# A change to a kernel

A Trainium2 kernel in Tile. Each change is traced through the code before it is run; then its result is given, and at the end why.

## The inputs

From the reference program:

~~~python
D_MODEL = 1024
BATCH = 1
SEQ = 256
DEPTH = 1
N_ATTN_HEADS = 8
HEAD_DIM = 64
ATTN_WIDTH = N_ATTN_HEADS * HEAD_DIM
N_RG_BLOCKS = 8
RG_WIDTH = 512
RG_BLOCK = RG_WIDTH // N_RG_BLOCKS
MIX_WIDTH = ATTN_WIDTH + RG_WIDTH
IN_COLS = 3 * ATTN_WIDTH + 2 * RG_WIDTH
DILATED_PATTERNS = ((128, 1), (512, 4), (2048, 16))
BAND_BLOCK = 64
ROPE_THETA = 10000.0
CONV_WIDTH = 4
CONV_PAD_LEFT = 2
CONV_PAD_RIGHT = 1
RG_C = 8.0
N_MEM = 256
N_CROSS_HEADS = 4
CROSS_HEAD_DIM = 128
CROSS_WIDTH = N_CROSS_HEADS * CROSS_HEAD_DIM
D_FF = 4 * D_MODEL
NORM_EPS = 1e-6
NEG_BIG = -1e30
DEPTH_2 = 2
N_BRANCH = 4
BRANCH_WIDTH = 256
MLA_HEADS = 4
MLA_Q_LORA = 384
MLA_KV_LORA = 128
MLA_NOPE = 64
MLA_ROPE = 32
MLA_V = 64
FNET_GROUPS = 4
FNET_GROUP_DIM = 64
DIFF_HEADS = 4
DIFF_HEAD_DIM = 32
HGRN_HEADS = 4
HGRN_KEY_DIM = 64
HGRN_VAL_DIM = 64
HGRN_CHUNK = 64
D_FF_2 = -(-8 * D_MODEL // (3 * 256)) * 256
Q_BLOCK = 128
EPS = 1e-6
IN_TOTAL = sum(IN_WIDTHS)
_drawn_inputs = setup_inputs
def setup_inputs(seed=0):
    out = dict(first_inputs(seed))
    for name, value in second_inputs(seed + 1).items():
        if name != "x":
            out[name + "_2"] = value
    return out
def setup_inputs(seed=0):
    import zlib
    import numpy as np
    out = dict(_drawn_inputs(seed))
    spreads = {}
    factors = {'rg_a_b': 8.0,
     'rg_x_b': 8.0,
     'norm_cross_g': 8.0,
     'norm_mem_g': 4.862,
     'mla_g_qa_2': 8.0,
     'mla_g_kva_2': 8.0,
     'mla_g_qn_2': 8.0,
     'mla_g_kn_2': 8.0,
     'diff_g_qn_2': 8.0,
     'diff_g_kn_2': 8.0,
     'diff_lk2_2': 3.487,
     'diff_g_sub_2': 8.0,
     'hgrn_g_on_2': 7.758,
     'ln_ffn_2': 3.156}
    for name, (base, spread) in spreads.items():
        noise = np.random.default_rng([zlib.crc32(name.encode()), seed]).standard_normal(out[name].shape)
        drawn = base * np.exp(spread * noise) if base else spread * noise
        out[name] = jnp.asarray(drawn.astype(out[name].dtype))
    for name, factor in factors.items():
        out[name] = (out[name] * factor).astype(out[name].dtype)
    return out
~~~

## The kernel

This version passes the check below. Parts that the changes do not touch are left out, as marked.

~~~python
import math
from contextlib import ExitStack
import numpy as np
import concourse.bass as bass
import concourse.tile as tile
from concourse import mybir
F32 = mybir.dt.float32
F32R = mybir.dt.float32r
BF16 = mybir.dt.bfloat16
I32 = mybir.dt.int32
U8 = mybir.dt.uint8
AF = mybir.ActivationFunctionType
OP = mybir.AluOpType
AX = mybir.AxisListType.X
PSUM = bass.MemoryType.PSUM
T = 256
D = 1024
KD = D // 128
EPS = 1e-6
FF2 = 2816
TB = 8
LAYERS = 2
BRANCHES = (1, 0, 2, 3)
OUT_ORDER = (4, 5, 6, 7, 0, 1, 2, 3)
NL, NX = 3, 4
NW = 5
SB = 8
WARM = 36
G4, H2 = 16, 12
A0, A1 = 2, 4
X0, X1 = 1, 3
D0, D1 = 2, 4
M0, M1 = 1, 2
HA, HR, HM, HN = 200, 100, 100, 400
OFF = {}
_o = 0
for _n, _w in (("c_q", 384), ("c_kv", 128), ("k_rope", 32), ("fnet", 256), ("dq", 256), ("dk", 256),
               ("dv", 256), ("hq", 256), ("hi", 256), ("hff", 256), ("hfb", 256), ("hg", 256),
               ("gate", 4096)):
    OFF[_n] = (_o, _w)
    _o += _w
def _cols(name):
    o, w = OFF[name]
    return np.arange(o, o + w)
def _forget_cols():
    f, b = _cols("hff").reshape(4, 64), _cols("hfb").reshape(4, 64)
    return np.stack([f, b], 1).reshape(-1)
def _krope_cols():
    o, _ = OFF["k_rope"]
    t1, t2 = np.arange(o, o + 16), np.arange(o + 16, o + 32)
    return np.concatenate([t2, t1, t2, t1, t1, t2, t1, t2])
def plan():
    p = []
    r = np.arange
    def f(key, idx, cols, order=None):
        p.append((key, idx, cols, "F" if order is None else order))
    def t(key, idx, cols):
        p.append((key, idx, cols, "T"))
    t("w_in", (0,), 1536 + r(512))
    f("w_in", (0,), r(512))
    f("w_in", (0,), 512 + r(512))
    t("w_in", (0,), 1024 + r(512))
    f("w_in", (0,), 2048 + r(512))
    f("w_ck", (0,), r(512))
    f("w_out", (0,), r(1024), OUT_ORDER)
    f("w_cq", (0,), r(512))
    t("w_cv", (0,), r(512))
    f("w_co", (0,), r(1024))
    f("w_mlp_in", (0,), r(4096))
    f("w_mlp_out", (0,), r(1024))
    for l in range(LAYERS):
        f("w_in_2", (l,), _forget_cols())
        t("w_in_2", (l,), _cols("fnet"))
        for n in ("hq", "hg", "dq", "dk", "c_kv"):
            f("w_in_2", (l,), _cols(n))
        f("w_in_2", (l,), _krope_cols())
        f("w_in_2", (l,), _cols("c_q"))
        t("w_in_2", (l,), np.concatenate([_cols("hi"), _cols("dv")]))
        for n in BRANCHES:
            w = 1024 if n != BRANCHES[-1] else 256
            for o in range(0, 1024, w):
                f("w_in_2", (l,), _cols("gate")[n * 1024 + o:n * 1024 + o + w])
                f("w_branch_2", (l, n), o + r(w))
        f("w_out_2", (l,), r(1024))
        f("w_gate_up_2", (l,), np.concatenate(
            [np.concatenate([j * 128 + r(128), FF2 + j * 128 + r(128)]) for j in range(FF2 // 128)]))
        f("w_down_2", (l,), r(1024))
    return p
def stream_array(inp):
    tiles = []
    for key, idx, cols, kind in plan():
        w = np.asarray(inp[key])[idx][:, cols]
        k, n = w.shape
        w = w.reshape(k // 128, 128, n)
        if not isinstance(kind, str):
            w, kind = w[list(kind)], "F"
        if kind == "F":
            w = w.reshape(k // 128, 128, n // 128, 128).transpose(2, 0, 1, 3).reshape(-1, 128, 128)
        else:
            w = w.reshape(k // 128, 128, n // 128, 128).transpose(0, 2, 1, 3).reshape(-1, 128, 128)
        tiles.append(w)
    a = np.concatenate(tiles, axis=0)
    assert a.shape[0] % TB == 0, a.shape
    return np.ascontiguousarray(a.reshape(-1, TB, 128, 128).transpose(0, 2, 1, 3)).reshape(-1, 128, TB * 128)
class Cols:
    def __init__(self):
        self.at, self.parts, self.n = {}, [], 0
    def add(self, name, a):
        a = np.ascontiguousarray(a, dtype=np.float32).reshape(128, -1)
        self.at[name] = (self.n, a.shape[1])
        self.parts.append(a)
        self.n += a.shape[1]
    def array(self):
        return np.concatenate(self.parts, axis=1)
def fm(v):
    v = np.asarray(v)
    return np.moveaxis(v.reshape((v.shape[0] // 128, 128) + v.shape[1:]), 0, 1)
def rep(v, n):
    return np.tile(np.asarray(v), n)
def mla_rows(odd):
    plain = np.arange(64)
    a, b = 64 + np.arange(16), 80 + np.arange(16)
    return np.concatenate([a, b, b, a, plain] if odd else [plain, a, b, b, a])
def params(inp):
    c = Cols()
    for n in ("norm_mix_g", "norm_mem_g", "norm_cross_g", "norm_mlp_g"):
        c.add(n, fm(inp[n][0]))
    c.add("norm_final_g", fm(inp["norm_final_g"]))
    f32 = np.float32
    c.add("invf", np.tile((f32(10000.0) ** (-np.arange(32, dtype=f32) / f32(32))).astype(f32), 4))
    c.add("conv_w", fm(np.asarray(inp["conv_w"])[0].T))
    c.add("conv_b", fm(inp["conv_b"][0]))
    for n in ("rg_a_b", "rg_x_b", "rg_lambda"):
        c.add(n, fm(np.asarray(inp[n])[0].reshape(2, 512).T).transpose(0, 2, 1))
    for l in range(LAYERS):
        c.add(f"ln_mix{l}", fm(inp["ln_mix_2"][l]))
        c.add(f"ln_ffn{l}", fm(inp["ln_ffn_2"][l]))
        c.add(f"g_qa{l}", fm(inp["mla_g_qa_2"][l]))
        c.add(f"g_kva{l}", fm(inp["mla_g_kva_2"][l]))
        g = np.asarray(inp["mla_g_qn_2"][l])
        g = np.stack([g[mla_rows(0)], g[mla_rows(1)]], 1)
        c.add(f"mqg{l}", g)
        g = np.asarray(inp["mla_g_kn_2"][l])
        c.add(f"mkn{l}", np.concatenate([g[:64], g[:64]]))
        c.add(f"mkr{l}", np.concatenate([rep(np.concatenate([g[80:96], g[64:80]]), 2), rep(g[64:96], 2)]))
        for n, a in (("dgq", "diff_g_qn_2"), ("dgk", "diff_g_kn_2")):
# ... lines 147 to 154 left out
def small_weights(inp, l):
    uq = np.asarray(inp["mla_w_uq_2"][l])
    cols = np.concatenate([h * 96 + mla_rows(h % 2) for h in range(4)])
    uq = uq[:, cols].reshape(3, 128, 512).transpose(1, 0, 2).reshape(128, 1536)
    ukv = np.asarray(inp["mla_w_ukv_2"][l])
    kn = np.concatenate([h * 128 + np.arange(64) for h in range(4)])
    return np.concatenate([uq, ukv[:, kn], ukv[:, kn + 64]], axis=1)
def gate_blocks(inp):
    a = [np.asarray(inp[n])[0].reshape(2, 4, 2, 64, 64) for n in ("rg_a_w", "rg_x_w")]
    a = np.stack(a, 0)
    return np.ascontiguousarray(a.transpose(3, 4, 0, 1, 2, 5)).reshape(2, 64, 16, 64)
def constants():
# ... lines 167 to 169 left out
    c.add("sgn", np.tile(np.repeat([-1.0, 1.0], 32), 2))
    c.add("ssum", np.tile(np.eye(64), (2, 2)))
# ... lines 172 to 210 left out
def masks():
    s = np.arange(128)
    m = np.zeros((128, 7, 128))
    for li in range(7):
        b = 1 << li
        m[:, li] = (s[:, None] // (2 * b) == s[None] // (2 * b)) & (s[:, None] // b != s[None] // b)
    return m.reshape(128, 7 * 128).astype(np.uint8)
def bc(ap, shape):
    return ap.to_broadcast(shape)
class Kern:
    def __init__(self, ctx, tc, a, pcols, ccols, depth=5, ahead=2):
# ... lines 222 to 225 left out
        pool = lambda n, b, **k: ctx.enter_context(tc.tile_pool(name=n, bufs=b, **k))
# ... lines 227 to 248 left out
    def g4(self, name, dt=F32, shape=None):
        return self.gp.tile(shape or [128, 4, T], dt, name=name, tag="g4", bufs=G4)
    def small(self, name, n, dt=F32):
        return self.sp.tile([128, 16], dt, name=name, tag="small", bufs=24)[:, :n]
    def ps(self, name):
        return self.px.tile([128, 512], F32, name=name, tag="px")
    def pso(self, name):
        return self.po.tile([128, 512], F32, name=name, tag="po")
    def psl(self, name):
        return self.pl.tile([128, 512], F32, name=name, tag="pl")
    def C(self, name):
        o, n = self.cc.at[name]
        return self.ct[:, o:o + n]
    def G(self, name):
        o, n = self.pc.at[name]
        return self.pt[:, o:o + n]
    def _dma(self):
        if self.nd >= self.nblk:
            return
        w = self.wp.tile([128, TB * 128], F32, name="w", tag="w", bufs=NW)
# ... lines 269 to 278 left out
    def _split(self):
# ... lines 280 to 286 left out
        hi = self.wp.tile([128, SB * 128], F32R, name="whi", tag="whi", bufs=4)[:, :size * 128]
        lo = self.wp.tile([128, SB * 128], F32R, name="wlo", tag="wlo", bufs=4)[:, :size * 128]
# ... lines 289 to 292 left out
    def wtile(self, n=1):
        t0, size = self.parts[self.pi]
        while self.ns < min(self.pi + 1 + self.ahead, len(self.parts)):
            self._split()
        o = self.ti - t0
        assert o + n <= size
        hi, lo = self.blk_split[self.pi]
        self.ti += n
        if o + n == size:
            self.blk_split.pop(self.pi)
            self.pi += 1
        return hi[:, o * 128:(o + n) * 128], lo[:, o * 128:(o + n) * 128]
    def segment(self, key, idx, ncols, kind):
        assert self.plan[self.seg] == (key, idx, ncols, kind), (self.plan[self.seg], key, idx, ncols, kind)
        self.seg += 1
    def mm3(self, out, wh, wl, xh, xl, first, last, shared=False):
        mm = self.nc.tensor.matmul
        mm(out, wh, xh, start=first, stop=False, skip_group_check=shared)
        mm(out, wh, xl, start=False, stop=False, skip_group_check=shared)
        mm(out, wl, xh, start=False, stop=last, skip_group_check=shared)
    def split(self, hi, lo, src, scale=1.0):
        nc = self.nc
        nc.scalar.activation(hi, src, AF.Copy, scale=scale)
        if isinstance(scale, float) and scale == 1.0:
            nc.vector.tensor_tensor(lo, src, hi.bitcast(F32), op=OP.subtract)
        else:
            nc.vector.scalar_tensor_tensor(lo, src, scale, hi.bitcast(F32), op0=OP.mult, op1=OP.subtract)
    def rpow(self, name, src, n, mul, add):
        v = self.small("v", n)
        self.nc.vector.tensor_scalar(v, src, mul, add, op0=OP.mult, op1=OP.add)
        r = self.small(name, n)
        self.last_pow = self.nc.gpsimd.tensor_tensor(r, v, self.mhalf[:, :n], op=OP.pow)
        return r
    def bcast(self, r, cols, name):
        out = self.ps(name).rearrange("p (c t) -> p c t", t=T)
        for i, s in enumerate(cols):
            for h in range(2):
                x = r[:, h, s]
                n = x.shape[1]
                if n == 1:
                    src = x.to_broadcast([128, 128])
                else:
                    src = self.sp.tile([128, n, 128 // n], F32, name="rep", tag="rep", bufs=4)
                    self.nc.vector.tensor_copy(src, x.rearrange("p (n o) -> p n o", o=1)
                                               .to_broadcast([128, n, 128 // n]))
                    src = src.rearrange("p n o -> p (n o)")
                self.nc.tensor.transpose(out[:, i, h * 128:h * 128 + 128], src, self.C("ident"))
        return out
    def token_sums(self, ps, squares):
        for h in range(2):
            for i, (s, e) in enumerate(squares):
                self.nc.tensor.matmul(ps[:, h], s[:, h * 128:h * 128 + 128], e,
                                      start=(i == 0), stop=(i == len(squares) - 1))
class Norm:
    def __init__(self, K, n=KD, eng=None):
        self.K, self.n, self.k, self.filled = K, n, 0, 0
        self.eng = eng or K.nc.vector
        self.acc = None
    def square(self, src, scale=None):
        K = self.K
        n = src.shape[1]
        o = self.filled % 2
        if o == 0:
            self.sq = K.h2("sq")
        assert o + n <= 2
        if scale is None:
            K.nc.scalar.activation(self.sq[:, o:o + n], src, AF.Square)
        else:
            for c in range(n):
                K.nc.scalar.activation(self.sq[:, o + c], src[:, c], AF.Square, scale=scale[:, c:c + 1])
        self.filled += n
        if self.filled % 2 == 0:
            sq = self.sq
            K.defer(lambda: self.add(sq))
    def add(self, sq):
        K = self.K
        self.k += 2
        if self.acc is None:
            self.acc = sq
        else:
            self.eng.tensor_tensor(self.acc, self.acc, sq, op=OP.add)
        if self.k == self.n:
            a = self.acc
            self.eng.tensor_tensor(a[:, 0], a[:, 0], a[:, 1], op=OP.add)
    def sums(self):
        K = self.K
        assert self.k == self.n
        st = K.ps("ss")[:, :2]
        K.token_sums(st.rearrange("p (h n) -> p h n", h=2), [(self.acc[:, 0], K.C("ones")[:, :1])])
        return st
    def spread(self, r, name):
        K = self.K
        p = K.bcast(r.rearrange("p (h n) -> p h n", h=2), [slice(0, 1)], name + "p")
        b = K.sp.tile([128, T], F32, name=name + "b", tag="rb", bufs=3)
        K.nc.scalar.activation(b, p[:, 0, :], AF.Copy)
        return b
def run(gen):
    for _ in gen:
        pass
def interleave(filler, gens):
    gens = list(gens)
    fill = iter(filler)
    more = True
    while more or gens:
        if more:
            more = next(fill, StopIteration) is not StopIteration
        gens = [g for g in gens if next(g, StopIteration) is not StopIteration]
def advance(gens):
    return [g for g in gens if next(g, StopIteration) is not StopIteration]
def urgent(tc, gen, offset):
    while True:
        with tc.high_priority(offset):
            if next(gen, StopIteration) is StopIteration:
                return
        yield
class Body(Kern):
    def h2(self, name, dt=F32):
        return self.gp.tile([128, 2, T], dt, name=name, tag="h2", bufs=H2)
    def own(self, name, shape=None):
        return self.gp.tile(shape or [128, 2, T], F32, name=name, tag=name, bufs=1)
    def defer(self, f, n=1):
        while len(self.deferred) <= n:
            self.deferred.append([])
        self.deferred[n].append(f)
    def tick(self):
        if self.deferred:
            for f in self.deferred.pop(0):
                f()
    def boundary(self):
        self.tick()
        self.flush()
    def flush(self):
        p, self.pend = self.pend, []
        for f, a in p:
            f(*a)
    def lin(self, key, idx, M, act, consume, K=KD, fine=False, half=False, m0=0):
        self.segment(key, idx, M * 128, "F")
        for m in range(0, M, 2):
            n = min(2, M - m)
            ps = self.psl("pl").rearrange("p (c t) -> p c t", c=2)
            one = fine and m + 2 >= M
            for c in range(n):
                for k in range(K):
                    wh, wl = self.wtile()
                    xh, xl = act(k)
                    self.mm3(ps[:, c, :], wh, wl, xh, xl, k == 0, k == K - 1)
                self.tick()
                if c == n - 1 or one:
                    self.flush()
                if one:
                    consume(m0 + m + c, ps[:, c:c + 1], 1)
                if half and c < n - 1:
                    yield
            if n == 1:
                self.tick()
            if not one:
                self.pend.append((consume, (m0 + m, ps[:, :n], n)))
            yield
    def lin_w(self, key, idx, M, act, consume, K=KD, fine=False):
        self.segment(key, idx, M * 128, "F")
        mm = self.nc.tensor.matmul
        for m in range(0, M, 2):
            ps = self.pw.tile([128, 2, 2, T], F32, name="pw", tag="pw")
            one = fine and m + 2 >= M
            for c in range(2):
                for k in range(K):
                    wh, wl = self.wtile()
                    x = act(k)
                    mm(ps[:, c], wh, x, start=k == 0, stop=False, skip_group_check=True)
                    mm(ps[:, c, 0], wl, x[:, 0], start=False, stop=k == K - 1, skip_group_check=True)
                self.tick()
                if c == 1 or one:
                    self.flush()
                if one:
                    consume(m + c, ps[:, c:c + 1], 1)
            if not one:
                self.pend.append((consume, (m, ps, 2)))
            yield
    def joined(self, ps, n, name):
        t = self.h2(name)[:, :n]
        self.nc.scalar.activation(t, ps[:, :, 1], AF.Copy)
        self.nc.vector.tensor_tensor(t, ps[:, :, 0], t, op=OP.add)
        return t
    def lin_k(self, key, idx, M, act, consume, K=KD):
        self.segment(key, idx, M * 128, "T")
        ps = [self.ps("plk").rearrange("p (c t) -> p c t", c=2) for _ in range(M // 2)]
        for k in range(K):
            wh, wl = self.wtile(M)
            xh, xl = act(k)
            for c in range(M):
                s = slice(c * 128, c * 128 + 128)
                self.mm3(ps[c // 2][:, c % 2], wh[:, s], wl[:, s], xh, xl, k == 0 and c % 2 == 0, k == K - 1, True)
            if k >= K - 2:
                self.tick()
        for c in range(0, M, 2):
            self.pend.append((consume, (c, ps[c // 2], 2)))
        yield
    def lin_t(self, key, idx, ncols, act, consume, K=KD, steps=2):
        self.segment(key, idx, ncols, "T")
        ps = [self.psl("pl") for _ in range(2)]
        mm = self.nc.tensor.matmul
        for k in range(K):
            wh, wl = self.wtile(ncols // 128)
            xh, xl = act(k)
            for h in range(2):
                o = ps[h][:, :ncols]
                s = slice(h * 128, h * 128 + 128)
                mm(o, xh[:, s], wh, start=(k == 0), stop=False)
                mm(o, xh[:, s], wl, start=False, stop=False)
                mm(o, xl[:, s], wh, start=False, stop=(k == K - 1))
            if k % 2:
                self.boundary()
                if k < K - 1 and (k + 1) % (K // steps) == 0:
                    yield
        for h in range(2):
            consume(h, ps[h][:, :ncols])
        yield
    def drive(self, items):
        active = []
        for it in items:
            what, g = it if isinstance(it, tuple) else ("run", it)
            if what in ("start", "begin"):
                if what == "start":
                    self.flush()
                active.append(g)
            elif what == "need":
                self.flush()
                run(g)
            else:
                for _ in (g() if what == "lin" else g):
                    active = advance(active)
    def softmax(self, ps, scale, bias=None, normalize=True):
        nc = self.nc
        number = isinstance(scale, float)
        mx = self.small("mx", 2)
        src = ps
        if bias is not None:
            src = self.h2("sb")
            for q in range(2):
                nc.vector.tensor_tensor_reduce(src[:, q], ps[:, q], bias[:, q], 1.0, -3.0e38,
                                               OP.add, OP.max, mx[:, q:q + 1])
        else:
            nc.vector.tensor_reduce(mx, ps, AX, OP.max)
        nm = self.small("nm", 2)
        if number:
            nc.vector.tensor_scalar(nm, mx, -scale, None, op0=OP.mult)
        else:
            nc.vector.scalar_tensor_tensor(nm, mx, -1.0, scale, op0=OP.mult, op1=OP.mult)
        p = self.h2("p")
        den = self.small("den", 2)
        for q in range(2):
            nc.scalar.activation(p[:, q], src[:, q], AF.Exp, bias=nm[:, q:q + 1],
                                 scale=scale if number else scale[:, q:q + 1], accum_out=den[:, q:q + 1])
        rd = self.small("rd", 2)
        nc.vector.reciprocal(rd, den)
        if normalize:
            for q in range(2):
                nc.vector.tensor_scalar(p[:, q], p[:, q], rd[:, q:q + 1], None, op0=OP.mult)
        return p, rd
    def times(self, p, r):
        for q in range(2):
            self.nc.scalar.activation(p[:, q], p[:, q], AF.Copy, scale=r[:, q:q + 1])
    def transpose_p(self, p):
        pt = self.ps("ptp").rearrange("p (k t) -> p k t", k=2)
        for k in range(2):
            for q in range(2):
                self.nc.tensor.transpose(pt[:, k, q * 128:q * 128 + 128], p[:, q, k * 128:k * 128 + 128],
                                         self.C("ident"))
        s = self.h2("pts")
        self.nc.scalar.activation(s, pt, AF.Copy)
        return s
    def swap(self, src, n):
        s = self.h2("sw")
        for b in range(0, 128, n):
            o = b ^ n
            self.nc.sync.dma_start(s[o:o + n], src[b:b + n])
        return s
    def square(self, src, name="sq"):
        s = self.h2(name)
        self.nc.scalar.activation(s, src, AF.Square)
        return s
    def setup(self):
        nc, a, cst = self.nc, self.a, self.cst
        self.h = cst.tile([128, KD, T], F32, name="h")
        self.misc = cst.tile([128, 512], F32, name="misc")
        self.pt = cst.tile([128, a["P"].shape[1]], F32, name="pt")
        self.ct = cst.tile([128, a["C"].shape[1]], F32, name="ct")
        self.xx = cst.tile([128, KD, 2, T], F32R, name="xx")
        self.xh, self.xl = self.xx[:, :, 0], self.xx[:, :, 1]
        z = cst.tile([128, 128], BF16, name="warm")
# ... lines 583 to 598 left out
    def setup_late(self):
        nc, a, cst = self.nc, self.a, self.cst
        self.gb = [self.g4(f"gb{i}", shape=[128, 8, 128]) for i in range(2)]
        for i in range(2):
            nc.gpsimd.memset(self.gb[i], 0.0)
            for s in range(2):
                nc.sync.dma_start(self.gb[i][64 * s:64 * s + 64, :, 64 * s:64 * s + 64],
                                    a["gw"][s, :, 8 * i:8 * i + 8])
    def load_mem(self):
        self.mem = [self.g4(f"mem{i}") for i in range(2)]
        for i in range(2):
            self.nc.sync.dma_start(self.mem[i], self.a["memT"][:, 4 * i:4 * i + 4])
    def derived(self):
# ... lines 612 to 616 left out
        nc.vector.tensor_tensor(ab, t, lam, op=OP.max)
        one = self.misc[:, 16:24]
        nc.gpsimd.memset(one, math.e)
        nab = self.small("l2", 8)
        nc.vector.tensor_scalar(nab, ab, -1.0, None, op0=OP.mult)
        u = self.small("l3", 8)
        nc.gpsimd.tensor_tensor(u, one, nab, op=OP.pow)
        d = self.small("l4", 8)
        nc.vector.tensor_scalar(d, u, 2.0, None, op0=OP.add)
# ... lines 626 to 652 left out
    def rope_tables(self):
# ... lines 654 to 657 left out
        def new():
            n[0] += 1
            return buf[(n[0] - 1) // 16][:, (n[0] - 1) % 16]
        def ts(x, s1, s2, o0, o1):
            y = new()
            g.tensor_scalar(y, x, s1, s2, op0=o0, op1=o1)
            return y
        def tt(x, y, op):
            z = new()
            g.tensor_tensor(z, x, y, op=op)
            return z
        MAGIC = 12582912.0
        def rnd(x, s):
            return ts(ts(x, s, MAGIC, OP.mult, OP.add), -MAGIC, 1.0, OP.add, OP.mult)
        def mul(x, s):
            return ts(x, s, 0.0, OP.mult, OP.add)
        C = (6.283203125, -1.7818063497543335e-05, 2.430837753308879e-10)
# ... lines 675 to 684 left out
        def turns(k, parts):
            w = mul(k, parts[0])
            w = tt(w, rnd(w, 1.0), OP.subtract)
            w = tt(w, mul(k, parts[1]), OP.add)
            return tt(w, mul(k, parts[2]), OP.add)
# ... lines 690 to 707 left out
        self.rope = cst.tile([128, 2, T], F32, name="rope")
    def rope_spread(self):
# ... lines 710 to 713 left out
        sel = self.gp.tile([128, 4, 128], F32, name="sel", tag="h2", bufs=H2)
# ... lines 715 to 723 left out
    def prep(self, src, k0, norm, g, xh, xl, n):
        for k in range(k0, k0 + n):
            self.split(xh[:, k], xl[:, k], src[:, k], scale=g[:, k:k + 1])
        norm.square(src[:, k0:k0 + n])
    def act(self, xh, xl):
        return lambda k: (xh[:, k], xl[:, k])
    def norm_later(self, norm, name, at=2, width=D):
        out = {}
        def first():
            out["r"] = self.rpow(name + "r", norm.sums(), 2, 1.0 / width, EPS)
        def second():
            out["b"] = norm.spread(out["r"], name)
        def ahead(f):
            with self.tc.high_priority(HN):
                f()
        self.defer(lambda: ahead(first), at)
        self.defer(lambda: ahead(second), at + 1)
        return out
    def bT(self, b, c=2):
        return b.rearrange("p (o t) -> p o t", o=1).to_broadcast([128, c, T])
    def block1(self):
        nc = self.nc
        V = nc.vector
# ... lines 747 to 749 left out
        for j in range(8):
            self.prep(h, j, n1, self.G("norm_mix_g"), self.xh, self.xl, 1)
        r1 = self.norm_later(n1, "n1", 1)
        self.derived()
        tables = self.rope_tables()
# ... lines 755 to 779 left out
        def c_u(k, ps, n):
            V.tensor_tensor(ut[:, k:k + n], ps, self.bT(r1["b"], n), op=OP.mult)
# ... lines 782 to 788 left out
        def c_rope(dst):
            def f(k, ps, n):
                qe = self.h2("qe")
                V.tensor_tensor(qe, ps, self.bT(r1["b"]), op=OP.mult)
                sw = self.swap(qe, 32)
                def later():
                    V.tensor_tensor(qe, qe, self.bT(self.rope[:, 0]), op=OP.mult)
                    V.tensor_tensor(sw, sw, self.bT(self.rope[:, 1]), op=OP.mult)
                    V.tensor_tensor(dst[:, k:k + 2], qe, sw, op=OP.add)
                self.defer(later)
            return f
# ... lines 800 to 833 left out
                last = nc.scalar.activation(s, tr, AF.Tanh)
                V.scalar_tensor_tensor(ti, ti, 1.0, uc, op0=OP.add, op1=OP.mult)
                yield
                nc.scalar.activation(e, e, AF.Identity, bias=1.0)
                V.scalar_tensor_tensor(tr, s, 1.0, e, op0=OP.add, op1=OP.mult)
                V.scalar_tensor_tensor(e, tr, 4.0, e, op0=OP.subtract, op1=OP.mult)
                V.tensor_tensor(ti, ti, e, op=OP.mult)
                pre.append((tr, ti, s, e))
                yield
            with self.tc.issue_after(last.ins):
                for tr, ti, s, e in pre:
                    nc.scalar.activation(s, s, AF.Sqrt, scale=1.0 / 16)
            yield
            for z, (tr, ti, s, e) in enumerate(pre):
                V.tensor_tensor(ti, ti, s, op=OP.mult)
                nc.scalar.activation(e, e, AF.Identity, bias=self.minus, scale=-0.5)
                for k in range(4):
                    if z == 0:
                        V.tensor_tensor_scan(tr[:, k], e[:, k], ti[:, k], 0.0, OP.mult, OP.subtract)
                    else:
                        V.tensor_tensor_scan(tr[:, k, ::-1], e[:, k, ::-1], ti[:, k, ::-1], 0.0,
                                             OP.mult, OP.subtract)
                yield
            self.hh = pre[0][0]
            V.tensor_tensor(self.hh, pre[0][0], pre[1][0], op=OP.add)
        rg = urgent(self.tc, rglru(), HR)
        def late():
            self.load_mem()
            for _ in range(3):
                yield
            self.rope_spread()
            yield
        yt = self.g4("yt")
        def c_y(k, ps, n):
            y = yt[:, k:k + 2]
            V.tensor_tensor(y, ps, self.bT(r1["b"]), op=OP.mult)
            w = self.h2("yw")
            nc.scalar.activation(w, y, AF.Square, scale=math.sqrt(0.044715))
            V.scalar_tensor_tensor(w, w, 1.0, y, op0=OP.add, op1=OP.mult)
            nc.scalar.activation(w, w, AF.Tanh, scale=math.sqrt(2 / math.pi))
            V.scalar_tensor_tensor(y, w, 1.0, y, op0=OP.add, op1=OP.mult)
        vv = self.g4("vv", shape=[128, 2, 512])
        def c_v(half, ps):
            nc.scalar.activation(vv[:, half], ps, AF.Copy, scale=r1["r"][:, half:half + 1])
        mix_h = [self.g4(f"mxh{i}", F32R) for i in range(2)]
        mix_l = [self.g4(f"mxl{i}", F32R) for i in range(2)]
        lnc = self.h2("lnc")
        o, n = self.cc2.at["lnc"]
        nc.sync.dma_start(lnc.rearrange("p q t -> p (q t)"), self.a["C2"][:, o:o + n])
        def attention():
            yield
            live = {}
            po = None
            for s in range(8 + A1):
                if s < 8:
                    c, r0 = divmod(s, 2)
                    r = slice(64 * r0, 64 * r0 + 64)
                    ps = self.ps("sc").rearrange("p (q t) -> p q t", q=2)
                    for q in range(2):
                        nc.tensor.matmul(ps[:, q], qr[r, c, q * 128:q * 128 + 128], kr[r, c], start=True, stop=True)
                    live[s] = self.softmax(ps, 0.125, lnc)[0]
                if 0 <= s - A0 < 8:
                    live[s - A0] = self.transpose_p(live[s - A0])
                if 0 <= s - A1:
                    hd = s - A1
                    if hd % 4 == 0:
                        po = self.pso("po").rearrange("p (c t) -> p c t", c=2)
                    pt = live.pop(hd)
                    o = po[64 * (hd % 2):64 * (hd % 2) + 64, (hd // 2) % 2]
                    for k in range(2):
                        nc.tensor.matmul(o, vv[:, k, hd * 64:hd * 64 + 64], pt[:, k], start=(k == 0), stop=(k == 1))
                    if hd % 4 == 3:
                        i = 2 * (hd // 4)
                        self.split(mix_h[0][:, i:i + 2], mix_l[0][:, i:i + 2], po)
                yield
        def rec():
            for i in (0, 2):
                y = yt[:, i:i + 2]
                V.tensor_tensor(y, y, self.hh[:, i:i + 2], op=OP.mult)
                self.split(mix_h[1][:, i:i + 2], mix_l[1][:, i:i + 2], y, scale=0.5)
            yield
        ck = self.g4("ck")
        cv = self.g4("cv", shape=[128, 2, 512])
        mact = lambda k: (mh[k // 4][:, k % 4], ml[k // 4][:, k % 4])
        def c_ck(k, ps, n):
            V.tensor_tensor(ck[:, k:k + 2], ps, self.bT(rm["b"]), op=OP.mult)
        def c_cv(half, ps):
            nc.scalar.activation(cv[:, half], ps, AF.Copy, scale=rm["r"][:, half:half + 1])
        lw = lambda c: self.lin("w_in", (0,), 4, x, c, half=True)
        mp = mem_prep()
        at = urgent(self.tc, attention(), HA)
        self.drive([("begin", late()), ("begin", rg), lw(c_rope(qr)), ("begin", mp), lw(c_rope(kr)),
                    ("start", at), self.lin_t("w_in", (0,), 512, x, c_v, steps=4), lw(c_y),
                    self.lin("w_ck", (0,), 4, mact, c_ck, half=True), ("need", rg), ("need", rec()), ("need", at)])
        self.flush()
        n2 = Norm(self)
        xact = self.act(self.xh, self.xl)
        def residual(norm, g, scale=None, also=None):
            def f(k, ps, n):
                hs = h[:, k:k + n]
                if scale is None:
                    V.tensor_tensor(hs, ps, hs, op=OP.add)
                else:
                    t = self.joined(ps, n, "rs")
                    V.tensor_tensor(t, t, self.bT(scale["b"], n), op=OP.mult)
                    V.tensor_tensor(hs, hs, t, op=OP.add)
                self.prep(h, k, norm, g, self.xh, self.xl, n)
                if also:
                    also[0].square(hs, also[1][:, k:k + n])
            return f
        self.residual = residual
        xmix = lambda k: (mix_h[OUT_ORDER[k] // 4][:, k % 4], mix_l[OUT_ORDER[k] // 4][:, k % 4])
        run(self.lin("w_out", (0,), 8, xmix,
                     residual(n2, self.G("norm_cross_g")), fine=True))
        self.flush()
        r2 = self.norm_later(n2, "n2")
        cq = self.g4("cq")
        def c_cq(k, ps, n):
            V.tensor_tensor(cq[:, k:k + n], ps, self.bT(r2["b"], n), op=OP.mult)
        ch, cl = self.g4("ch", F32R), self.g4("cl", F32R)
        def cross():
            live = {}
            po = None
            for s in range(4 + X1):
                if s < 4:
                    ps = self.ps("sc").rearrange("p (q t) -> p q t", q=2)
                    for q in range(2):
                        nc.tensor.matmul(ps[:, q], cq[:, s, q * 128:q * 128 + 128], ck[:, s], start=True, stop=True)
                    live[s] = self.softmax(ps, float(128 ** -0.5))[0]
                if 0 <= s - X0 < 4:
                    live[s - X0] = self.transpose_p(live[s - X0])
                if 0 <= s - X1:
                    hd = s - X1
                    if hd % 2 == 0:
                        po = self.pso("po").rearrange("p (c t) -> p c t", c=2)
                    pt = live.pop(hd)
                    for k in range(2):
                        nc.tensor.matmul(po[:, hd % 2], cv[:, k, hd * 128:hd * 128 + 128], pt[:, k],
                                         start=(k == 0), stop=(k == 1))
                    if hd % 2:
                        self.split(ch[:, hd - 1:hd + 1], cl[:, hd - 1:hd + 1], po)
                yield
        at = urgent(self.tc, cross(), HA)
        self.drive([self.lin("w_cq", (0,), 4, xact, c_cq, half=True), ("start", at),
                    self.lin_t("w_cv", (0,), 512, mact, c_cv, steps=4), ("need", at)])
        n3 = Norm(self)
        run(self.lin("w_co", (0,), 8, self.act(ch, cl), residual(n3, self.G("norm_mlp_g")), K=4, fine=True))
        self.flush()
        r3 = self.norm_later(n3, "n3")
        hid = [self.g4(f"hd{i}", F32R, [128, 2, 2, T]) for i in range(16)]
        def c_mlp(k, ps, n):
            t = self.joined(ps, n, "rl")
            t2 = self.h2("rl2")
            V.scalar_tensor_tensor(t2, t, 0.0, t, op0=OP.max, op1=OP.mult)
            self.split(hid[k // 2][:, :, 0], hid[k // 2][:, :, 1], t2)
        run(self.lin_w("w_mlp_in", (0,), 32, lambda k: self.xx[:, k], c_mlp))
        self.flush()
        b3 = r3["b"]
        V.tensor_tensor(b3, b3, b3, op=OP.mult)
        n4, n5 = Norm(self), Norm(self)
        gg = self.misc[:, 240:248]
        V.tensor_tensor(gg, self.G("norm_final_g"), self.G("ln_mix0"), op=OP.mult)
        run(self.lin_w("w_mlp_out", (0,), 8, lambda k: hid[k // 2][:, k % 2],
                     residual(n4, gg, scale=r3, also=(n5, self.G("norm_final_g"))), K=32, fine=True))
        self.flush()
        return n4, n5
    def between(self, n4, n5):
        V, h = self.nc.vector, self.h
        out = {}
        def first():
            r4 = self.rpow("n4r", n4.sums(), 2, 1.0 / D, EPS)
            s = self.small("n5s", 2)
            V.tensor_tensor(s, n5.sums(), r4, op=OP.mult)
            V.tensor_tensor(s, s, r4, op=OP.mult)
            r5 = self.rpow("n5r", s, 2, 1.0 / D, EPS)
            out["r4"] = r4
            out["r"] = self.small("n45", 2)
            V.tensor_tensor(out["r"], r5, r4, op=OP.mult)
        def second():
            out["b"] = n4.spread(out["r"], "n45")
            out["b4"] = n4.spread(out["r4"], "n4")
        def third():
            for k in range(KD):
                V.scalar_tensor_tensor(h[:, k], h[:, k], self.G("norm_final_g")[:, k:k + 1], out["b4"],
                                       op0=OP.mult, op1=OP.mult)
                if k % 2:
                    yield
        self.defer(first, 2)
        self.defer(second, 3)
        self.closing = third()
        return out
    def hgrn_bounds(self):
        V = self.nc.vector
        lb = self.G("lb").rearrange("p (l n) -> p l n", l=2)
        d = self.small("lbd", 4)
        V.tensor_tensor(d, lb[:, 1], lb[:, 0], op=OP.subtract)
        t = self.small("lbt", 4)
        self.nc.scalar.activation(t, d, AF.Tanh, scale=0.5)
        self.cA = self.misc[:, 200:208].rearrange("p (a b) -> p a b", a=2)
        self.cB = self.misc[:, 208:216].rearrange("p (a b) -> p a b", a=2)
        V.memset(self.cA[:, 0], 0.5)
        V.memset(self.cB[:, 0], 0.5)
        V.tensor_scalar(self.cB[:, 1], t, -0.25, 0.25, op0=OP.mult, op1=OP.add)
        V.tensor_scalar(self.cA[:, 1], t, 0.25, 0.75, op0=OP.mult, op1=OP.add)
        self.cN = self.misc[:, 216:224].rearrange("p (a b) -> p a b", a=2)
        V.tensor_scalar(self.cN, self.cB, -1.0, None, op0=OP.mult)
    def diff_lambdas(self):
        nc, V = self.nc, self.nc.vector
        lq = self.h2("lq")
        lq = lq.rearrange("p c t -> p (c t)")[:, :256]
        a = self.a["lq"]
        nc.sync.dma_start(lq, bass.AP(tensor=a.tensor, offset=a.offset, ap=[[0, 128], [1, 256]]))
        q = lq.rearrange("p (l n i d) -> p l n i d", l=2, n=2, i=2)
        pr = self.h2("lqp").rearrange("p c t -> p (c t)")[:, :128].rearrange("p (l n d) -> p l n d", l=2, n=2)
        for l in range(2):
            V.tensor_tensor(pr[:, l], q[:, l, :, 0], q[:, l, :, 1], op=OP.mult)
        sm = self.small("lqs", 4)
        V.tensor_reduce(sm, pr.rearrange("p l n d -> p (l n) d"), AX, OP.add)
        e = self.small("lqe", 4)
        ec = self.misc[:, 224:228]
        nc.gpsimd.memset(ec, math.e)
        nc.gpsimd.tensor_tensor(e, ec, sm, op=OP.pow)
        self.lam = self.misc[:, 232:234]
        for l in range(2):
            init = 0.8 - 0.6 * math.exp(-0.3 * l)
            V.tensor_tensor(self.lam[:, l:l + 1], e[:, 2 * l:2 * l + 1], e[:, 2 * l + 1:2 * l + 2], op=OP.subtract)
            V.tensor_scalar(self.lam[:, l:l + 1], self.lam[:, l:l + 1], init, None, op0=OP.add)
    def layer(self, l, rx, nxt):
        nc = self.nc
        V = nc.vector
        h = self.h
        x = self.act(self.xh, self.xl)
        sw = [self.g4(f"sw{i}") for i in range(2)]
        for i in range(2):
            nc.sync.dma_start(sw[i].rearrange("p c t -> p (c t)"), self.a["S"][l, :, i * 1024:(i + 1) * 1024])
        sw = [w.rearrange("p c t -> p (c t)") for w in sw]
        uq = lambda k, hd: (sw[0], sw[1])[(k * 512 + hd * 128) // 1024][:, (k * 512 + hd * 128) % 1024:][:, :128]
        ukn, uv = sw[1][:, 512:768], sw[1][:, 768:1024]
        lam_init = 0.8 - 0.6 * math.exp(-0.3 * l)
        tabs, dt = self.g4("tabs"), self.g4("dt")
        o, _ = self.cc2.at["qtab"]
        nc.sync.dma_start(tabs[:, :3].rearrange("p c t -> p (c t)"), self.a["C2"][:, o:o + 3 * T])
        o, _ = self.cc2.at["dcos"]
        nc.sync.dma_start(dt[:, 0:3:2], bass.AP(tensor=self.a["C2"].tensor, offset=self.a["C2"].offset + o,
                                                ap=[[self.a["C2"].shape[1], 128], [0, 2], [1, T]]))
        nc.sync.dma_start(dt[:, 1:4:2], bass.AP(tensor=self.a["C2"].tensor, offset=self.a["C2"].offset + o + T,
                                                ap=[[self.a["C2"].shape[1], 128], [0, 2], [1, T]]))
        tq, tk = tabs[:, 0:2], tabs[:, 2]
        for i in range(2):
            V.tensor_scalar(tq[:, i], tq[:, i], self.G(f"mqg{l}")[:, i:i + 1], None, op0=OP.mult)
        V.tensor_scalar(tk, tk, self.G(f"mkr{l}"), None, op0=OP.mult)
        for i, n in enumerate(("dgq", "dgk")):
            V.tensor_scalar(dt[:, 2 * i], dt[:, 2 * i], self.G(f"{n}{l}"), None, op0=OP.mult)
            V.tensor_scalar(dt[:, 2 * i + 1], dt[:, 2 * i + 1], self.G(f"{n}s{l}"), None, op0=OP.mult)
        gc = self.small("gc", 2)
        V.tensor_scalar(gc[:, 0:1], self.G(f"g_sub{l}"), 1.0 - lam_init, None, op0=OP.mult)
        V.tensor_scalar(gc[:, 1:2], self.G(f"g_on{l}"), 0.5, None, op0=OP.mult)
        oh = [self.g4(f"oh{i}", F32R) for i in range(2)]
        ol = [self.g4(f"ol{i}", F32R) for i in range(2)]
        def out_split(n, src):
            i, o = divmod(2 * n, 4)
            self.split(oh[i][:, o:o + 2], ol[i][:, o:o + 2], src)
        def scaled(dst):
            def f(k, ps, n):
                V.tensor_tensor(dst[:, k:k + n], ps, self.bT(rx["b"], n), op=OP.mult)
            return f
# ... lines 1100 to 1105 left out
        vh = self.g4("vh", shape=[128, 2, 512])
        at = [self.g4(f"at{i}", shape=[128, 8, 128]) for i in range(2)]
        tots = [self.sp.tile([128, 512 >> i], F32, name=f"tot{i}", tag=f"tot{i}", bufs=1) for i in range(2)]
        def c_forget(k, ps, n):
            t = self.h2("zt")
            V.tensor_tensor(t, ps, self.bT(rx["b"]), op=OP.mult)
            nc.scalar.activation(t, t, AF.Tanh, scale=0.5)
            for c in range(2):
                i = k + c
                a, b = self.cA[:, l, i:i + 1], self.cB[:, l, i:i + 1]
                nc.scalar.activation(fz[:, i], t[:, c], AF.Identity, bias=a, scale=b)
                nc.scalar.activation(hk[:, i], t[:, c], AF.Identity, bias=b, scale=self.cN[:, l, i:i + 1])
        def c_hq(j, ps, n):
            for par in range(2):
                r, o = slice(64 * par, 64 * par + 64), slice(64 - 64 * par, 128 - 64 * par)
                V.tensor_tensor(q0[r, par::2], ps[r], rx["b"][r].rearrange("p (o t) -> p o t", o=1)
                                .to_broadcast([64, 2, T]), op=OP.mult)
                nc.scalar.activation(q0[o, par::2], q0[r, par::2], AF.Copy)
        def c_hg(j, ps, n):
            V.tensor_tensor(hgt, ps, self.bT(rx["b"]), op=OP.mult)
            nc.scalar.activation(hgt, hgt, AF.Tanh, scale=0.5)
        def hgrn():
            ad, ao = at
            V.tensor_tensor(hq, q0, fz, op=OP.mult)
            yield
# ... lines 1131 to 1142 left out
            mk = self.sp.tile([128, 1024], U8, name="mk", tag="rb", bufs=3)[:, :896]
            nc.sync.dma_start(mk, self.a["M"])
            for li in range(7):
                B = 1 << li
                nb = 512 // B
                qz = self.gp.tile([128, 4, T], F32, name="qz", tag="qz", bufs=2)
                nc.gpsimd.memset(qz, 0.0)
                for z in range(2):
                    half = lambda a: a[rows[z]].rearrange("p h (n s b) -> p (h n) s b", s=2, b=B)[:, :, 1 - z]
                    nc.scalar.activation(half(qz), half(hq), AF.Copy)
                for hp in range(2):
                    ps = self.ps("ph").rearrange("p (k t) -> p k t", k=4)
# ... lines 1155 to 1161 left out
                    def view(a, o, *dims):
                        a = a[rows[z]]
                        return bass.AP(tensor=a.tensor, offset=a.offset + o, ap=[list(a.ap[0]), *dims])
# ... lines 1165 to 1211 left out
            def stack(dst, src, order):
                parts = [self.h2("dhi", F32R), self.h2("dlo", F32R)]
                self.split(*parts, src)
                for r0 in range(4):
                    for i, p in enumerate(order):
                        nc.sync.dma_start(dst[r0 // 2][32 * i:32 * i + 32, r0 % 2::2].bitcast(F32),
                                          parts[p][32 * r0:32 * r0 + 32].bitcast(F32))
# ... lines 1219 to 1258 left out
        def c_kv(j, ps, n):
            V.tensor_tensor(ckv, ps[:, 0], rx["b"], op=OP.mult)
        def c_kr(j, ps, n):
            V.tensor_tensor(kro, ps[:, 0], rx["b"], op=OP.mult)
# ... lines 1263 to 1358 left out
        fx = self.own("fx")
        def c_vh(half, ps):
            nc.scalar.activation(vh[:, half], ps, AF.Copy, scale=rx["r"][:, half:half + 1])
        def c_fx(half, ps):
            nc.scalar.activation(fx[:, half], ps, AF.Copy, scale=rx["r"][:, half:half + 1])
        def fnet():
            dft = self.own("dft")
            o, _ = self.cc2.at["dft"]
            nc.sync.dma_start(dft.rearrange("p s n -> p (s n)"), self.a["C2"][:, o:o + 2 * T])
            pf = self.ps("pf").rearrange("p (c t) -> p c t", c=2)
# ... lines 1369 to 1374 left out
            py = self.ps("py").rearrange("p (c t) -> p c t", c=2)
# ... lines 1376 to 1387 left out
        L = (l,)
# ... lines 1389 to 1391 left out
        def c_gate(n, m):
            if m == 0:
                gates[n] = [self.g4(f"gt{i}") for i in range(2)]
            def f(k, ps, c):
                t = self.h2("gz")
                V.tensor_tensor(t, ps, self.bT(rx["b"]), op=OP.mult)
                i, o = divmod(k, 4)
                nc.scalar.activation(gates[n][i][:, o:o + 2], t, AF.Tanh, scale=0.5)
            return f
# ... lines 1401 to 1405 left out
            def f(k, ps, c):
                i, o = divmod(k, 4)
                g, a = gates[n][i][:, o:o + c], acc[i][:, o:o + c]
                if n == BRANCHES[0]:
                    V.scalar_tensor_tensor(a, g, 1.0, ps, op0=OP.add, op1=OP.mult)
                else:
                    V.scalar_tensor_tensor(g, g, 1.0, ps, op0=OP.add, op1=OP.mult)
                    V.tensor_tensor(a, a, g, op=OP.add)
                if n == BRANCHES[-1]:
                    self.split(mh[i][:, o:o + c], ml[i][:, o:o + c], a, scale=0.5)
            return f
        mixers = {n: urgent(self.tc, m, HM) for n, m in ((3, hgrn()), (2, diff()), (0, mla()), (1, fnet()))}
        items = [self.lin(k2, L, 4, x, c_forget), self.lin_t(k2, L, 256, x, c_fx), ("start", mixers[1]), self.lin(k2, L, 2, x, c_hq), ("start", mixers[3]),
                 self.lin(k2, L, 2, x, c_hg), self.lin(k2, L, 2, x, scaled(dqe)), self.lin(k2, L, 2, x, scaled(dke)),
                 ("start", mixers[2]),
                 self.lin(k2, L, 1, x, c_kv), self.lin(k2, L, 1, x, c_kr), self.lin(k2, L, 3, x, scaled(cq)),
                 ("start", mixers[0]),
                 self.lin_t(k2, L, 512, x, c_vh)]
        for n in BRANCHES:
            if n == BRANCHES[2] and self.closing:
                items.append(("begin", self.closing))
                self.closing = None
            M = 8 if n != BRANCHES[-1] else 2
            for m in range(0, 8, M):
                items.append(("lin", lambda n=n, m=m, M=M: self.lin(k2, L, M, x, c_gate(n, m), m0=m)))
                items.append(("need", mixers[n]))
                items.append(("lin", lambda n=n, m=m, M=M: self.lin(
                    "w_branch_2", (l, n), M,
                    lambda k: (oh[n // 2][:, 2 * (n % 2) + k], ol[n // 2][:, 2 * (n % 2) + k]), c_merge(n, m),
                    K=2, m0=m)))
        self.drive(items)
        self.flush()
        n6 = Norm(self)
        run(self.lin("w_out_2", L, 8, lambda k: (mh[k // 4][:, k % 4], ml[k // 4][:, k % 4]),
                     self.residual(n6, self.G(f"ln_ffn{l}")), fine=True))
        self.flush()
        r6 = self.norm_later(n6, "n6")
        fw = [self.g4(f"fw{i}", F32R, [128, 2, 2, T]) for i in range(11)]
        def c_glu(k, ps, n):
            t = self.joined(ps, n, "gl")
            V.tensor_tensor(t[:, 0], t[:, 0], r6["b"], op=OP.mult)
            nc.scalar.activation(t[:, 0], t[:, 0], AF.Silu)
            V.tensor_tensor(t[:, 1], t[:, 0], t[:, 1], op=OP.mult)
            f = fw[k // 4][:, k // 2 % 2]
            self.split(f[:, 0], f[:, 1], t[:, 1])
# ... lines 1451 to 1469 left out
    def block2(self, n4, n5, out):
# ... lines 1471 to 1474 left out
        for l in range(LAYERS):
            last = l == LAYERS - 1
            norm = None if last else Norm(self)
            def nxt(r6, last=last, norm=norm, l=l):
                if not last:
                    return self.residual(norm, self.G(f"ln_mix{l + 1}"), scale=r6)
                def f(k, ps, n):
                    t = self.joined(ps, n, "rs")
                    V.tensor_tensor(t, t, self.bT(r6["b"], n), op=OP.mult)
                    V.tensor_tensor(t, t, h[:, k:k + n], op=OP.add)
                    self.nc.sync.dma_start(out[:, k:k + n], t)
                return f
            run(self.layer(l, rx, nxt))
            self.flush()
            if not last:
                rx = self.norm_later(norm, "nx")
def emit(tc, a, pcols, ccols, out):
    with ExitStack() as ctx:
        K = Body(ctx, tc, a, pcols, ccols)
        K.block2(*K.block1(), out)
# ... lines 1495 to 1510 left out
def kernel(**inputs):
# ... lines 1512 to 1516 left out
    for name, x in arr.items():
        x = np.ascontiguousarray(x)
        arrays[f"in_{name}_dram"] = x
        a[name] = nc.dram_tensor(f"in_{name}_dram", x.shape, mybir.dt.from_np(x.dtype), kind="ExternalInput").ap()
    out = nc.dram_tensor("out_0_dram", (128, KD, T), F32, kind="ExternalOutput").ap()
# ... lines 1522 to 1527 left out
~~~

## The check

Each version is built for the chip and then run in the instruction-level simulator with its race detector on. The run must end, and the outputs must be finite and agree with the reference within bounds. A version can fail by a data race, a semaphore race, a deadlock, NaN or inf, wrong values, a read of memory that it has not written, or a refusal by the build. The simulator fills memory that was never written with NaN and refuses most reads of bytes that still belong to an earlier tile. Tile gives a tile its slot at its first write; tiles of one tag take their slots in the order in which the code first writes them, while other ready work may be reordered; a deadlock over slots is found when the kernel is built.

## Change 1, to the kernel above

~~~diff
--- before.py
+++ after.py
@@ -26,9 +26,9 @@
 NW = 5
 SB = 8
 WARM = 36
-G4, H2 = 16, 12
+G4, H2 = 16, 10
 A0, A1 = 2, 4
-X0, X1 = 1, 3
+X0, X1 = 1, 5
 D0, D1 = 2, 4
 M0, M1 = 1, 2
 HA, HR, HM, HN = 200, 100, 100, 400
@@ -437,7 +437,7 @@
                     xh, xl = act(k)
                     self.mm3(ps[:, c, :], wh, wl, xh, xl, k == 0, k == K - 1)
                 self.tick()
-                if c == n - 1 or one:
+                if c == n - 1 or one or half:
                     self.flush()
                 if one:
                     consume(m0 + m + c, ps[:, c:c + 1], 1)
@@ -946,12 +946,14 @@
         run(self.lin("w_out", (0,), 8, xmix,
                      residual(n2, self.G("norm_cross_g")), fine=True))
         self.flush()
-        r2 = self.norm_later(n2, "n2")
+        r2 = self.norm_later(n2, "n2", 1)
         cq = self.g4("cq")
         def c_cq(k, ps, n):
             V.tensor_tensor(cq[:, k:k + n], ps, self.bT(r2["b"], n), op=OP.mult)
         ch, cl = self.g4("ch", F32R), self.g4("cl", F32R)
         def cross():
+            yield
+            yield
             live = {}
             po = None
             for s in range(4 + X1):
@@ -974,7 +976,7 @@
                         self.split(ch[:, hd - 1:hd + 1], cl[:, hd - 1:hd + 1], po)
                 yield
         at = urgent(self.tc, cross(), HA)
-        self.drive([self.lin("w_cq", (0,), 4, xact, c_cq, half=True), ("start", at),
+        self.drive([("begin", at), self.lin("w_cq", (0,), 4, xact, c_cq, half=True),
                     self.lin_t("w_cv", (0,), 512, mact, c_cv, steps=4), ("need", at)])
         n3 = Norm(self)
         run(self.lin("w_co", (0,), 8, self.act(ch, cl), residual(n3, self.G("norm_mlp_g")), K=4, fine=True))
~~~

### Trace

1. The hunks in order.
 - `H2` goes from 12 to 10: two fewer slots of tag "h2" (2 KiB per partition each). `X1` goes from 3 to 5: the value matmuls of `cross` come two steps later.
 - `lin`: with `half`, `flush` also runs at c=0. This touches `w_in` (qr, kr, y), `w_ck` and `w_cq`.
 - `norm_later(n2, "n2", 1)`: both deferred parts come one tick earlier.
 - `cross` gets two leading yields and is entered by "begin" before `w_cq`.

2. Is `n2` complete when `first` runs? At the end of `w_out`, `m=6` runs with `one`. At c=0 the flush consumes m=4 and defers its add. The c=1 tick shifts the list, and `consume(7)` defers the last add. The list is then [[add4],[add6]]. `at=1` makes it [[add4],[add6, first],[second]]. `add6` precedes `first` in one list, so `assert self.k == self.n` sees 8.

3. Ticks of `w_cq`. m0c0: add4, nothing pending, yield (cross yield 1). m0c1: add6 and first; `c_cq(0)` is queued, yield (cross yield 2). m2c0: `second` sets `r2["b"]`, then the new flush runs `c_cq(0)` and writes `cq[:, 0:2]`; yield, s=0 reads `cq[:, 0]`. m2c1: `c_cq(2)` queued, yield, s=1 reads `cq[:, 1]`. The two added yields are exactly the delay needed.

4. `w_cv`, `steps=4`: yields at k=1, 3, 5 and the end. At k=1 `boundary()` flushes `c_cq(2)` first, so s=2 reads a written `cq[:, 2]`. s=3 comes at k=3 and s=4 at k=5. Does s=4 touch `cv`? With `X1`=5, `0 <= s - X1` is false there. The final yield follows `consume(h, ...)`, so s=5 (hd 0) reads a written `cv`. The old value 3 would have read too early here; 5 closes it. `range(4 + X1)` ends at s=8, hd 3, with `split` at hd 1 and 3.

5. PSUM tag "pl": without the flush of "start", the tile of `c_cq(2)` is live while `lin_t` first writes two more. Does that need a third slot? The passing layer has `self.lin(k2, L, 4, x, c_forget), self.lin_t(k2, L, 256, x, c_fx)` with no flush between, which builds the same three live tiles. The pool therefore already holds at least three.

6. Early flush in block 1. It is set in time. Lines 755 to 779 and 782 to 788 are left out, so other ticks there are unseen.

7. `c_rope(0)` is consumed at m2c0 and its `later` is deferred by 1: m2c1 pops the list before it, kr m0c0 pops `later`. `late()` reaches `rope_spread` on its fourth advance, the m2c1 yield, before that tick. `self.rope` is written first if `rope_spread` emits directly; its body is partly left out. For kr(2), the "start" flush is unchanged.

8. `c_ck(0)` moves from m2c1 to m2c0 and needs `rm["b"]`. `mem_prep` is left out. It starts before kr and has 12 advances before `w_ck`, whose matmuls already need `mh`; it would have to run on past all of them, into `w_ck`, for the missing tick to matter.

9. Ten "h2" slots. In `cross` the peak is four transposed tiles held at s=4 plus a p in passage: about 5. In `attention` at the write of p_s: lnc, sb, p_s, p_{s-1}, p_{s-2}, pts_{s-3}, pts_{s-4}, which is 7. A memory norm's accumulator and open square make 9. `yw` and the `residual` squares are short-lived or come at other points. That fits 10, less whatever `rglru` takes, unseen.

10. Layers: diff with `D0, D1 = 2, 4` would hold about 5, if its loop is shaped like `attention`; mla with `M0, M1 = 1, 2` about 3; `gz` one. The sum is near 9, but `diff`, `mla` and `hgrn` are partly left out, so the count cannot be finished. This is the place where a slot cycle could arise.

11. Space shrinks by 4 KiB. No new operand or engine pairing appears; `cq`, `ch`, `cl` keep their order of first writes in "g4".

12. Weighing: every printed dependency of the earlier start closes, the riskiest read being `cv` at s=5, closed by `consume(h, ps[h][:, :ncols])` before the last yield. A slot deadlock from `H2 = 10` is possible but not shown. The forecast is a pass.

Verdict before the run: it passes the check (chance of passing: 66 in 100).

### Result

The version passed the check. It also gave the right result on a Trainium2 chip.

## Why change 1 passed

A near version read memory that it had not written, or went out of bounds:

~~~text
RuntimeError: Attempt to read data for sbuf tensor cv_487 (id: 100) accessed memory that's potentially conflicting with
  - s_934 (line 250, 
~~~

From that version to this one:

~~~diff
--- before.py
+++ after.py
@@ -29,5 +29,5 @@
 G4, H2 = 16, 10
 A0, A1 = 2, 4
-X0, X1 = 1, 3
+X0, X1 = 1, 5
 D0, D1 = 2, 4
 M0, M1 = 1, 2
~~~

The riskiest place is the read of `cv` in `cross`. `drive` advances `cross` once per yield. The two bare yields use the first two of `w_cq`'s four advances, so s=0 and s=1 fall on its last two. `lin_t` with `steps=4` yields after k=1, 3 and 5 and once more at the end, so s=2, 3, 4 and 5 fall on those. Only the last yield follows `consume(h, ps[h][:, :ncols])`, which writes both halves of `cv` through `c_cv`. With `X1` = 5, `if 0 <= s - X1` first holds at s=5, just after that write.

The near version differs only in `X1` = 3. There hd 0 is read at s=3 and hd 1 at s=4, both before any line had written `cv`. Tile orders accesses as the code traces them, so such a read has no earlier write to wait for. The message names a read of `cv_487` in bytes that conflict with `s_934`; it does not name the instruction, likely the value matmul of hd 0. The deciding order comes from the code; the refusal of such a read is a rule of the simulator, confirmed by the message.

`cq` holds too: at `w_cq`'s m=2, c=0, `second` runs in `self.tick()` and the new flush then runs `c_cq(0)`, ahead of s=0.

The trace in hindsight. The forecast was right. Step 4 decided it: it placed s=3 at k=3, s=4 at k=5 and s=5 after `consume`, and said that 3 "would have read too early", which the near run shows. No step's conclusion is shown false here, but the inference of step 5 does not hold. Recounted: eight advances up to s=5, twelve before `w_ck`, seven "h2" tiles in `attention`, 4 KiB freed.

Step 5's "therefore" does not follow: the read of the pending tile by `c_forget` does not depend on the matmuls of `lin_t` and may be scheduled ahead of the one that waits for a slot, so the layer's sequence does not exclude two slots; the pool's size is not printed. Steps 6 to 8 rest in part on left-out lines, and the "9" of steps 9 and 10 on guesses about unseen generators. The run settles these doubts: ten "h2" slots build without a deadlock, and the early flushes find their tables and norms written.

To carry over. When a consuming generator is started earlier beside the producer that it is advanced by, count the yields and check that its first read of each tile is traced after the line that writes that tile; here the lag `X1` had to cover a producer that writes only before its last yield.
